# A change to a kernel

A Trainium2 kernel in Tile for eight cores. Each change is traced through the code before it is run; then its result is given, and at the end why.

## The inputs

From the reference program:

~~~python
D_MODEL = 2048
BATCH = 1
SEQ = 256
DEPTH = 1
D_FF = 5632
FFN_RES_SCALE = 0.5
FOURIER_WIDTH = D_MODEL // 2
FOURIER_GROUPS = 4
FOURIER_GROUP_DIM = FOURIER_WIDTH // FOURIER_GROUPS
LRU_WIDTH = D_MODEL // 2
LRU_HEADS = 8
LRU_HEAD_DIM = LRU_WIDTH // LRU_HEADS
LRU_C = 8.0
N_DIRECTIONS = 2
CONV_WIDTH = 4
CONV_PAD_LEFT = 2
CONV_PAD_RIGHT = CONV_WIDTH - 1 - CONV_PAD_LEFT
N_BRANCHES = 2
IN_WIDTH = FOURIER_WIDTH + 2 * LRU_WIDTH + N_BRANCHES * D_MODEL
RMS_EPS = 1e-6
kernel_name = 'hybrid_fnet_rglru_macaron_encoder'
_drawn_inputs = setup_float32
def setup_float32(seed: int = 0) -> dict:
    key = jax.random.key(0)
    ks = jax.random.split(key, 24)
    L, D, F = DEPTH, D_MODEL, D_FF
    H, Hd = LRU_HEADS, LRU_HEAD_DIM
    def nrm(k, shape, fan_in):
        return jax.random.normal(k, shape, jnp.float32) * (fan_in ** -0.5)
    def gain(k, shape):
        return 1.0 + 0.01 * jax.random.normal(k, shape, jnp.float32)
    def bias(k, shape):
        return 0.01 * jax.random.normal(k, shape, jnp.float32)
    a_c = jax.random.uniform(ks[14], (L, N_DIRECTIONS, H, Hd), jnp.float32, 0.9, 0.999)
    s_lam = a_c ** (1.0 / LRU_C)
    lru_lambda = jnp.log(s_lam) - jnp.log1p(-s_lam)
    return {
        'x': jax.random.normal(ks[0], (BATCH, SEQ, D), jnp.float32),
        'ffn1_norm': gain(ks[1], (L, D)),
        'ffn1_w_gate': nrm(ks[2], (L, D, F), D),
        'ffn1_w_up': nrm(ks[3], (L, D, F), D),
        'ffn1_w_down': nrm(ks[4], (L, F, D), F),
        'mix_norm': gain(ks[5], (L, D)),
        'w_in': nrm(ks[6], (L, D, IN_WIDTH), D),
        'b_gates': bias(ks[7], (L, N_BRANCHES, D)),
        'conv_w': nrm(ks[8], (L, CONV_WIDTH, LRU_WIDTH), CONV_WIDTH),
        'conv_b': bias(ks[9], (L, LRU_WIDTH)),
        'lru_wa': nrm(ks[10], (L, N_DIRECTIONS, H, Hd, Hd), Hd),
        'lru_ba': bias(ks[11], (L, N_DIRECTIONS, H, Hd)),
        'lru_wx': nrm(ks[12], (L, N_DIRECTIONS, H, Hd, Hd), Hd),
        'lru_bx': bias(ks[13], (L, N_DIRECTIONS, H, Hd)),
        'lru_lambda': lru_lambda,
        'proj_a': nrm(ks[15], (L, FOURIER_WIDTH, D), FOURIER_WIDTH),
        'proj_b': nrm(ks[16], (L, LRU_WIDTH, D), LRU_WIDTH),
        'w_out': nrm(ks[17], (L, D, D), D),
        'ffn2_norm': gain(ks[18], (L, D)),
        'ffn2_w_gate': nrm(ks[19], (L, D, F), D),
        'ffn2_w_up': nrm(ks[20], (L, D, F), D),
        'ffn2_w_down': nrm(ks[21], (L, F, D), F),
        'final_norm': gain(ks[22], (D,)),
    }
def setup_float32(seed=0):
    import zlib
    import numpy as np
    out = dict(_drawn_inputs(seed))
    spreads = {}
    factors = {'ffn1_norm': 8.0,
     'mix_norm': 23.437,
     'b_gates': 46.238,
     'lru_ba': 64.0,
     'lru_bx': 53.038,
     'ffn2_norm': 63.893,
     'final_norm': 32.016,
     'conv_b': 8.0}
    for name, (base, spread) in spreads.items():
        noise = np.random.default_rng([zlib.crc32(name.encode()), seed]).standard_normal(out[name].shape)
        drawn = base * np.exp(spread * noise) if base else spread * noise
        out[name] = __import__('jax').numpy.asarray(drawn.astype(out[name].dtype))
    for name, factor in factors.items():
        out[name] = (out[name] * factor).astype(out[name].dtype)
    return out
def setup_inputs():
    return {k: jnp.asarray(v).astype(jnp.bfloat16) for k, v in setup_float32(0).items()}
~~~

## The kernel

This version passes the check below. Lines that stand in the diff are not repeated here, as marked.

~~~python
import numpy as np
from concourse import mybir, bass
from concourse.masks import make_identity
BF = mybir.dt.bfloat16
F32 = mybir.dt.float32
AF = mybir.ActivationFunctionType
OP = mybir.AluOpType
AX = mybir.AxisListType
ET = mybir.EngineType
G8 = [list(range(8))]
D = 2048
P = 128
T = 256
F = 704
EPS = 1e-6
def input_shard_spec():
    s = ("core_a", "core_b", "hbm")
    spec = {k: (None, None, s) for k in (
        "ffn1_w_gate", "ffn1_w_up", "ffn1_w_down", "ffn2_w_gate", "ffn2_w_up", "ffn2_w_down",
        "proj_a", "proj_b", "w_out", "b_gates", "conv_w")}
    for k in ("lru_wa", "lru_wx"):
        spec[k] = (None, None, s, None, None)
    for k in ("lru_ba", "lru_bx", "lru_lambda"):
        spec[k] = (None, None, s, None)
    for k in ("mix_norm", "ffn2_norm", "conv_b"):
        spec[k] = (None, s)
    spec["final_norm"] = (s,)
    return spec
def _dft():
    n = np.arange(256)
    ang = 2.0 * np.pi * ((n[:, None] * n[None, :]) % 256) / 256.0
    c = (np.cos(ang) / 16.0).astype(np.float32)
    s = (np.sin(ang) / 16.0).astype(np.float32)
    return c, s
def kernel(tc, ins, outs):
    nc = tc.nc
    V, S, PE, PO, SP = nc.vector, nc.scalar, nc.tensor, nc.gpsimd, nc.sync
    pid = nc.partition_id()
    import ml_dtypes
    c, s = _dft()
    cs_np = np.concatenate([c, s], axis=1).astype(ml_dtypes.bfloat16)
    cg_np = np.stack([c, -s], axis=0).astype(ml_dtypes.bfloat16)
    cs_dram = nc.inline_tensor(cs_np, name="dft_seq")
    cg_dram = nc.inline_tensor(cg_np, name="dft_grp")
    from contextlib import ExitStack
# ... lines 46 to 52 stand in the diff
        ps = pool("ps", bufs=6, space=bass.MemoryType.PSUM)
        pt = pool("pt", bufs=2, space=bass.MemoryType.PSUM)
        tmp = pool("tmp", bufs=2)
        ep_cm = tc.tile_pool(name="early", bufs=1)
        ep = ep_cm.__enter__()
        def mm(shape=(P, 512), dt=F32):
            return ps.tile([P, 512], F32, name="mm", tag="mm")
        xn = ep.tile([P, 2, D], BF, name="xn")
        junkt = wp.tile([P, 2, D], BF, name="junk", tag="wi")
        junk, junk2 = junkt[:, 0, :], junkt[:, 1, :]
        xv = ins["x"][0].rearrange("(t p) c -> p t c", p=P)
        for q in range(4):
# ... lines 65 to 70 stand in the diff
        V.tensor_copy(idb[:], idf[:])
        onf = cst.tile([P, P], F32, name="onf")
        V.memset(onf[:], 1.0)
        onb = cst.tile([P, 1], BF, name="onb")
# ... lines 75 to 81 stand in the diff
                tc.add_manual_dep(b.ins, wq[-4].ins.name,
# ... lines 83 to 88 stand in the diff
            g, u = wv(pre + "_w_gate"), wv(pre + "_w_up")
            g1 = wp.tile([P, 16, 2, 384], BF, name="gu_a", tag="gu_a")
            g2 = wp.tile([P, 16, 704], BF, name="gu_b", tag="gu_b")
            for k in range(0, 16, 2):
                wdma(out=g1[:, k:k + 2, 0, :], in_=g[:, k:k + 2, 0:384])
                wdma(out=g1[:, k:k + 2, 1, :], in_=u[:, k:k + 2, 0:384])
            for k in range(0, 16, 2):
                wdma(out=g2[:, k:k + 2, 0:320], in_=g[:, k:k + 2, 384:704])
                wdma(out=g2[:, k:k + 2, 384:704], in_=u[:, k:k + 2, 384:704])
            return g1, g2
        def tail_copy(g2):
# ... lines 100 to 106 stand in the diff
            for j in (0, 1, 2):
                for h in (0, 4):
                    wdma(out=d[:, j, h:h + 4, :], in_=w[j * 128:j * 128 + 128, h:h + 4, :])
            wdma(out=dt_tail[0:64, :, :], in_=w[640:704, :, :])
            for j in (3, 4):
                for h in (0, 4):
                    wdma(out=d[:, j, h:h + 4, :], in_=w[j * 128:j * 128 + 128, h:h + 4, :])
            return d
        gu1 = load_gu("ffn1")
        dn1 = load_down("ffn1", "dn")
        H1 = [rp.tile([P, 8, 256], BF, name=f"h1_{j}", tag=f"h{j}") for j in range(6)]
        X1 = [rp.tile([P, 8, 2, 128], BF, name=f"x1_{h}", tag=f"xg{h}") for h in range(2)]
        Q1 = [rp.tile([P, 8], F32, name=f"q1_{h}", tag=f"q{h}") for h in range(2)]
        YF = rp.tile([P, 8, 256], BF, name="yf", tag="y0")
        YB = rp.tile([P, 8, 256], BF, name="yb", tag="y1")
        MG = [rp.tile([P, 8, 2, 128], BF, name=f"mg{h}", tag=f"mg{h}") for h in range(2)]
        pg = pt.tile([P, 512], F32, name="tr", tag="tr")
        pgb = pg[:].bitcast(BF)
        PE.transpose(pgb[:, 0:16], g1row[:, :], idb[0:16, 0:16])
# ... lines 126 to 133 stand in the diff
                    k = 2 * k2 + kk
# ... lines 135 to 173 stand in the diff
            wdma(out=wi[:, k:k + 8, OZR:OZR + 128], in_=win[:, k:k + 8, bass.ds(pid * 128 + 1024, 128)])
        for k in range(0, 16, 4):
            wdma(out=wi[:, k:k + 4, OZF:OZF + 256], in_=win[:, k:k + 4, bass.ds((pid // 2) * 256, 256)])
        for k in (0, 8):
            wdma(out=wi[:, k:k + 8, OZG:OZG + 128], in_=win[:, k:k + 8, bass.ds(pid * 128 + 2048, 128)])
        for b in range(2):
            for k in range(0, 16, 4):
                wdma(out=wi[:, k:k + 4, OGT + b * 256:OGT + b * 256 + 256],
                             in_=win[:, k:k + 4, bass.ds(pid * 256 + 3072 + b * 2048, 256)])
        def rstd_of(q, n):
            v = tmp.tile([P, 2], F32, name="rv", tag="rv")
            V.tensor_scalar(v[:, 0:n], q, 1.0 / D, EPS, OP.mult, OP.add)
            r = cst.tile([P, 2], F32, name=f"rs{len(rs_list)}", tag=f"rs{len(rs_list)}")
            PO.tensor_tensor(r[:, 0:n], v[:, 0:n], mhalf[:, 0:n], OP.pow)
            rs_list.append(r)
            return r
        rs_list = []
        def bcast_rows(r, cols, R, offs):
            t_ = pt.tile([P, 512], F32, name="tr", tag="tr")
            for i, (cc_, o) in enumerate(zip(cols, offs)):
                dg = tmp.tile([P, P], F32, name="dg", tag="dg")
                V.tensor_scalar_mul(dg[:], idf[:], r[:, cc_:cc_ + 1])
                PE.matmul(t_[:, i * 128:i * 128 + 128], lhsT=onf[:], rhs=dg[:], start=(i == 0), stop=(i == len(cols) - 1))
            V.tensor_copy(R[:, offs[0]:offs[0] + 128 * len(cols)], t_[:, 0:128 * len(cols)])
        r0 = rstd_of(q0[:, 0:2], 2)
        R1 = cst.tile([P, T], F32, name="R1")
        def gu_evac(pst, R, n, dst):
            b = tmp.tile([P, 2, 256], F32, name="gus", tag="gus")
            V.tensor_tensor(b[:, :, 0:n], pst, R.unsqueeze(1).to_broadcast([P, 2, n]), OP.mult)
            sg = tmp.tile([P, 256], F32, name="sg", tag="sg")
            S.activation(sg[:, 0:n], b[:, 0, 0:n], AF.Silu)
            V.tensor_tensor(dst, sg[:, 0:n], b[:, 1, 0:n], OP.mult)
        def tail_evac(pst, R, n, dst):
            b = tmp.tile([P, 2, 256], F32, name="gus", tag="gus")
            V.tensor_tensor(b[0:64, 0, 0:n], pst[0:64], R[0:64], OP.mult)
            V.tensor_tensor(b[0:64, 1, 0:n], pst[64:128], R[64:128], OP.mult)
# ... lines 210 to 215 stand in the diff
        cc = cc_cm.__enter__()
        semi = [0]
        def ag(dst, src, pat="R p f -> S p R f"):
            sem = cc.sems[semi[0]]
# ... lines 220 to 233 stand in the diff
        tail_copy(gu1[1])
        def gu1_tile(m):
            pm_ = mm()
            for k in range(16):
                for w in range(2):
                    PE.matmul(pm_[:, w * 256:w * 256 + 256], lhsT=gu1[1][:, k, w * 384 + (m - 3) * 128:w * 384 + (m - 2) * 128], rhs=xT[:, k, :],
                              start=(k == 0 and w == 0), stop=(k == 15 and w == 1))
            gu_evac(pm_[:].rearrange("p (w t) -> p w t", w=2), R1[:], T, hl[:, m, :])
            ag(H1[m][:], hl[:, m, :])
        gu1_tile(3)
        tl = mm()
        for k in range(16):
            PE.matmul(tl[:, 0:256], lhsT=gu1[1][:, k, 256:384], rhs=xT[:, k, :], start=(k == 0), stop=(k == 15))
        tail_evac(tl[:, 0:256], R1[:], T, hl[:, 5, :])
        ag(H1[5][:], hl[:, 5, :])
        pps = pt.tile([P, 512], F32, name="tr", tag="tr")
        ppsb = pps[:].bitcast(BF)
        PE.transpose(ppsb[:, 0:32], prow[:, :], idb[0:32, 0:32])
        pm = cst.tile([P, 32], F32, name="pm")
        V.tensor_copy(pm[:], ppsb[:, 0:32])
        def par(name, i=0, n=1):
            return pm[:, rows[name] + i:rows[name] + i + n]
        hb = cst.tile([P, 8], F32, name="hb")
        V.tensor_scalar_mul(hb[:, 0:4], par("bg", 0, 4), 0.5)
        V.tensor_scalar_mul(hb[:, 4:6], par("ba", 0, 2), 0.5)
        V.tensor_scalar_mul(hb[:, 6:8], par("bx", 0, 2), 0.5)
        sp4 = cst.tile([P, 4], F32, name="sp4")
        S.activation(sp4[:, 2:4], par("lam", 0, 2), AF.Softplus, scale=-1.0)
        V.tensor_scalar_mul(sp4[:, 0:2], sp4[:, 2:4], -4.0)
        V.tensor_scalar_mul(sp4[:, 2:4], sp4[:, 2:4], 4.0)
        xres = cst.tile([P, 2, T], F32, name="xres", tag="xres")
        t_ = pt.tile([P, 512], F32, name="tr", tag="tr")
        tb = t_[:].bitcast(BF)
        for dt in range(2):
            for t in range(2):
                PE.transpose(tb[:, dt * 256 + t * 128:dt * 256 + t * 128 + 128], xr[:, t, dt * 128:(dt + 1) * 128], idb[:])
        S.activation(xres[:].rearrange("p a b -> p (a b)"), tb[:, 0:512], AF.Copy)
        gu1_tile(4)
        gu2 = load_gu("ffn2")
        def dweight(d, j, r, lo, n):
            if j < 5:
                return d[:, j, r, lo:lo + n]
            return dt_tail[:, r, lo:lo + n]
        JO = (0, 1, 2, 3, 5, 4)
        x1 = cst.tile([P, 2, T], F32, name="x1")
        x2 = cst.tile([P, 2, T], F32, name="x2")
        def finish_shard(acc, half, res, xnew, gname, nm):
            hs = slice(half * 128, half * 128 + 128)
            a3 = acc[:, 0:256].rearrange("p (d t) -> p d t", d=2)
            V.scalar_tensor_tensor(xnew[:, :, hs], a3, 0.5, res[:, :, hs], OP.mult, OP.add)
            xg = tmp.tile([P, 2, 128], BF, name="xg", tag="xg")
            V.tensor_scalar_mul(xg[:, 0, :], xnew[:, 0, hs], par(gname, 0))
            S.activation(xg[:, 1, :], xnew[:, 1, hs], AF.Copy, scale=par(gname, 1))
            sq = tmp.tile([P, 2, 128], BF, name="sq", tag="sq")
            S.activation(sq[:], xnew[:, :, hs], AF.Square)
            return xg, sq
        def ssq_mm(sq):
            t_ = pt.tile([P, 512], F32, name="tr", tag="tr")
            for dt in range(2):
                PE.matmul(t_[:, 0:1], lhsT=sq[:, dt, :], rhs=onb[:], start=(dt == 0), stop=(dt == 1))
            qs = tmp.tile([P, 1], F32, name="qs", tag="qs")
            V.tensor_copy(qs[:], t_[:, 0:1])
            return qs
        def q_to_rstd(q):
            v = tmp.tile([P, 1], F32, name="qv", tag="qv")
            V.reduce_sum(v[:], q[:], axis=AX.X)
            return rstd_of(v[:], 1)
        def down_t(d, H, half, mid=None):
            acc = mm()
            n = 0
            for j in JO:
                for r in range(8):
                    for dt in range(2):
                        PE.matmul(acc[:, dt * 128:dt * 128 + 128], lhsT=dweight(d, j, r, dt * 128, 128),
                                  rhs=H[j][:, r, half * 128:half * 128 + 128],
                                  start=(n == 0), stop=(n == 95))
                        n += 1
                        if mid and n == mid[0]:
                            mid[1]()
            return acc
        acc = down_t(dn1, H1, 0)
        xgA, sqA = finish_shard(acc, 0, xres, x1, "gm", "a")
        ag(X1[0][:], xgA[:], "R p d t -> S p R d t")
        st = {}
        def midA():
            qs = ssq_mm(sqA)
            ag(Q1[0][:], qs[:], "R p f -> S p (R f)")
        acc = down_t(dn1, H1, 1, (32, midA))
        xgB, sqB = finish_shard(acc, 1, xres, x1, "gm", "b")
        ag(X1[1][:], xgB[:], "R p d t -> S p R d t")
        rA = q_to_rstd(Q1[0])
        RM = cst.tile([P, T], F32, name="RM")
        ep_cm.__exit__(None, None, None)
        lp = pool("late", bufs=1)
        def acts(h, k):
            return X1[h][:, k // 2, k % 2, :]
        pj = wp.tile([P, 32, 256], BF, name="pj", tag="dn")
        for k in (0, 4):
            wdma(out=pj[:, k:k + 4, :], in_=wv("proj_a")[:, k:k + 4, :])
        for k in (0, 4):
            wdma(out=pj[:, 8 + k:12 + k, :], in_=wv("proj_b")[:, k:k + 4, :])
        for k in range(0, 16, 4):
            wdma(out=pj[:, 16 + k:20 + k, :], in_=wv("w_out")[:, k:k + 4, :])
        zr = lp.tile([P, T + 3], F32, name="zr")
        V.memset(zr[:, 0:2], 0.0)
        V.memset(zr[:, T + 2:T + 3], 0.0)
        zf = lp.tile([P, 2, 256], BF, name="zf")
        zg = lp.tile([P, T], F32, name="zg")
        tg = lp.tile([P, 4, T], BF, name="tg")
        rsm = {}
        def proj_w(acc, sl, off, h, n=128):
            for k in range(16):
                PE.matmul(acc[:, sl:sl + n], lhsT=wi[:, k, off:off + n], rhs=acts(h, k), start=(k == 0), stop=(k == 15))
        def z_rec(h):
            a = mm()
            proj_w(a, 0, OZR, h)
            return a
        def z_rec_ev(a, h):
            V.tensor_tensor(zr[:, 2 + h * 128:130 + h * 128], a[:, 0:128], RM[:, h * 128:h * 128 + 128], OP.mult)
        def z_four(h, r):
            a = mm()
            for k in range(16):
                PE.matmul(a[:, 0:256], lhsT=acts(h, k), rhs=wi[:, k, OZF:OZF + 256], start=(k == 0), stop=(k == 15))
            S.activation(zf[:, h, :], a[:, 0:256], AF.Copy, scale=r[:, 0:1])
        def z_gelu(h):
# ... lines 359 to 385 stand in the diff
        va = lp.tile([P, T], F32, name="va")
        V.tensor_scalar(va[:], zr[:, 0:T], par("cw", 0), par("cb"), OP.mult, OP.add)
        vb = lp.tile([P, T], F32, name="vb")
        V.scalar_tensor_tensor(vb[:], zr[:, 1:T + 1], par("cw", 1), va[:], OP.mult, OP.add)
        V.scalar_tensor_tensor(va[:], zr[:, 2:T + 2], par("cw", 2), vb[:], OP.mult, OP.add)
# ... lines 391 to 396 stand in the diff
        for dct in range(2):
            PE.matmul(gi[:, dct * 256:dct * 256 + 256], lhsT=lw[:, 2 + dct, :], rhs=v16[:], start=(dct == 0), stop=(dct == 1))
        tr_ = lp.tile([P, 2, T], F32, name="tr_")
# ... lines 400 to 428 stand in the diff
            a = mm()
            for t in range(2):
                PE.matmul(a[:], lhsT=zf[:, t, jt * 128:jt * 128 + 128], rhs=cs[:, t, :], start=(t == 0), stop=(t == 1))
            if jt == 0:
# ... lines 433 to 447 stand in the diff
        for z in range(2):
            for jt in range(2):
                PE.matmul(a[:, 0:256], lhsT=cg[:, z, jt, :], rhs=AB[:, jt, z * 256:z * 256 + 256], start=(n == 0), stop=(n == 3))
                n += 1
# ... lines 452 to 470 stand in the diff
            V.tensor_tensor(ml[:], m[:, 0:2, :], m[:, 2:4, :], OP.add)
            ag(MG[h][:], ml[:], "R p d t -> S p R d t")
        def outp(h):
            a = mm()
            n = 0
            for k in range(16):
                for dt in range(2):
                    PE.matmul(a[:, dt * 128:dt * 128 + 128], lhsT=pj[:, 16 + k, dt * 128:dt * 128 + 128],
# ... lines 479 to 486 stand in the diff
            t_ = rp.tile([P, 2, 8, 128], BF, name=f"h2_{j}", tag=f"h{j}")
            for h in range(2):
                H2[h][j] = t_[:, h]
        X2 = [rp.tile([P, 8, 2, 128], BF, name=f"x2_{h}", tag=f"xg{h}") for h in range(2)]
        Q2 = [rp.tile([P, 8], F32, name=f"q2_{h}", tag=f"q{h}") for h in range(2)]
        X3 = [rp.tile([P, 8, 256], BF, name=f"x3_{h}", tag=f"y{h}") for h in range(2)]
        Q3 = [rp.tile([P, 8], F32, name=f"q3_{h}", tag=f"qq{h}") for h in range(2)]
        cc_cm = tc.collective(replica_groups=G8, shared_outs=[H2[0][j] for j in range(6)] + [H2[1][j] for j in range(6)] + [t[:] for t in X2 + Q2 + X3 + Q3],
                              sems=20, stream="s2")
        cc = cc_cm.__enter__()
        semi[0] = 0
        acc = outp(0)
        xgA, sqA = finish_shard(acc, 0, x1, x2, "g2", "a")
        ag(X2[0][:], xgA[:], "R p d t -> S p R d t")
        acc = outp(1)
        qs = ssq_mm(sqA)
        ag(Q2[0][:], qs[:], "R p f -> S p (R f)")
        xgB, sqB = finish_shard(acc, 1, x1, x2, "g2", "b")
        ag(X2[1][:], xgB[:], "R p d t -> S p R d t")
        rA = q_to_rstd(Q2[0])
        RF = cst.tile([P, T], F32, name="RF")
        x2n = cst.tile([P, 2, 256], F32, name="x2n", tag="xres")
        hl2 = cst.tile([P, 2, 6, 128], BF, name="hl2", tag="hl")
        V.memset(hl2[64:128, :, 5, :], 0.0)
        def gu2_tile(h, m):
            pm_ = mm()
            for k in range(16):
                for w in range(2):
                    lt = gu2[0][:, k, w, m * 128:(m + 1) * 128] if m < 3 else gu2[1][:, k, w * 384 + (m - 3) * 128:w * 384 + (m - 2) * 128]
                    PE.matmul(pm_[:, w * 128:w * 128 + 128], lhsT=lt, rhs=X2[h][:, k // 2, k % 2, :],
                              start=(k == 0 and w == 0), stop=(k == 15 and w == 1))
            return pm_
        def gu2_ev(pm_, h, m):
            hs = slice(h * 128, h * 128 + 128)
            gu_evac(pm_[:, 0:256].rearrange("p (w t) -> p w t", w=2), RF[:, hs], 128, hl2[:, h, m, :])
            ag(H2[h][m], hl2[:, h, m, :])
        def gu2_tail(h):
            hs = slice(h * 128, h * 128 + 128)
            t_ = mm()
            for k in range(16):
                PE.matmul(t_[:, 0:128], lhsT=gu2[1][:, k, 256:384], rhs=X2[h][:, k // 2, k % 2, :], start=(k == 0), stop=(k == 15))
            tail_evac(t_[:, 0:128], RF[:, hs], 128, hl2[:, h, 5, :])
            ag(H2[h][5], hl2[:, h, 5, :])
# ... lines 530 to 556 stand in the diff
            for j in JO:
                for r in range(8):
                    PE.matmul(a[:, 0:256], lhsT=H2[h][j][:, r, :], rhs=dweight(dn2, j, r, 0, 256), start=(n == 0), stop=(n == 47))
                    n += 1
            return a
        ot = wp.tile([P, 2, 8, 256], BF, name="ot", tag="dn")
        for h in range(2):
            a = down_n(h)
            x3 = tmp.tile([P, 256], F32, name="x3", tag="x3")
# ... lines 566 to 579 stand in the diff
~~~

## The check

Each version is built for the chip and then run in the instruction-level simulator with its race detector on. The run must end, and the outputs must be finite and agree with the reference within bounds. A version can fail by a data race, a semaphore race, a deadlock, NaN or inf, wrong values, a read of memory that it has not written, or a refusal by the build. The simulator fills memory that was never written with NaN and refuses most reads of bytes that still belong to an earlier tile. Tile gives a tile its slot at its first write; tiles of one tag take their slots in the order in which the code first writes them, while other ready work may be reordered; a deadlock over slots is found when the kernel is built.

## Change 1, to the kernel above

~~~diff
--- before.py
+++ after.py
@@ -46,7 +46,7 @@
     es = ExitStack()
     with es:
         pool = lambda name, **k: es.enter_context(tc.tile_pool(name=name, **k))
-        es.enter_context(tc.manual_schedule(engines={ET.PE, ET.SP, ET.Pool, ET.Activation}))
+        es.enter_context(tc.manual_schedule(engines={ET.PE, ET.SP, ET.Pool, ET.Activation, ET.DVE}))
         cst = pool("cst", bufs=1)
         wp = pool("wp", bufs=1)
         rp = pool("rp", bufs=1)
@@ -65,6 +65,8 @@
             SP.dma_start(out=xn[:, :, q * 512:(q + 1) * 512], in_=xv[:, :, q * 512:(q + 1) * 512])
         g1row = cst.tile([16, P], BF, name="g1row")
         S.dma_start(out=g1row[:], in_=ins["ffn1_norm"].rearrange("o (k p) -> (o k) p", p=P))
+        warm = cst.tile([P, 512], BF, name="warm")
+        V.memset(warm[:], 0.0)
         idf = cst.tile([P, P], F32, name="idf")
         make_identity(nc, idf[:])
         idb = cst.tile([P, P], BF, name="idb")
@@ -75,7 +77,10 @@
         V.memset(onb[:], 1.0)
         mhalf = cst.tile([P, 2], F32, name="mhalf")
         V.memset(mhalf[:], -0.5)
-        wq = []
+        m3 = [mm() for _ in range(3)]
+        for _ in range(14):
+            PE.matmul(m3[0][:], lhsT=warm[:, 0:128], rhs=warm[:], start=True, stop=True)
+        wq, small = [], []
         def wdma(out, in_):
             b = SP.dma_start(out=out, in_=in_)
             if len(wq) >= 4:
@@ -83,6 +88,38 @@
                                   mybir.DependencyInfo(mybir.DependencyClass.Sync, mybir.DependencyReason.DATA),
                                   reason="bounded queue")
             wq.append(b)
+            if small and len(wq) > 10:
+                small.pop(0)()
+        prow = cst.tile([32, P], BF, name="prow")
+        V.memset(prow[:], 0.0)
+        rows = {}
+        nrow = 0
+        def prm(name, ap, n):
+            nonlocal nrow
+            small.append(lambda o=prow[nrow:nrow + n, :], i=ap: SP.dma_start(out=o, in_=i))
+            rows[name] = nrow
+            nrow += n
+        prm("gm", ins["mix_norm"].rearrange("o (k p) -> (o k) p", p=P), 2)
+        prm("g2", ins["ffn2_norm"].rearrange("o (k p) -> (o k) p", p=P), 2)
+        prm("bg", ins["b_gates"][0].rearrange("b (k p) -> b k p", p=P), 4)
+        prm("cw", ins["conv_w"][0], 4)
+        prm("cb", ins["conv_b"][:, :], 1)
+        prm("ba", ins["lru_ba"][0, :, 0, :], 2)
+        prm("bx", ins["lru_bx"][0, :, 0, :], 2)
+        prm("lam", ins["lru_lambda"][0, :, 0, :], 2)
+        xr = ep.tile([P, 2, 256], BF, name="xr")
+        small.append(lambda: SP.dma_start(out=xr[:], in_=xv[:, :, bass.ds(pid * 256, 256)]))
+        lw = cst.tile([P, 4, P], BF, name="lw")
+        small.append(lambda: SP.dma_start(out=lw[:, 0:2, :], in_=ins["lru_wa"][0, :, 0].rearrange("d i j -> i d j")))
+        small.append(lambda: SP.dma_start(out=lw[:, 2:4, :], in_=ins["lru_wx"][0, :, 0].rearrange("d i j -> i d j")))
+        cs = cst.tile([P, 2, 512], BF, name="cs")
+        small.append(lambda: SP.dma_start(out=cs[:], in_=cs_dram[:, :].rearrange("(t p) f -> p t f", p=P)))
+        cg = cst.tile([P, 2, 2, P], BF, name="cg")
+        for z in range(2):
+            small.append(lambda z=z: SP.dma_start(out=cg[:, z], in_=cg_dram[z].rearrange("(t p) f -> p t f", p=P)[:, :, bass.ds((pid % 2) * 128, 128)]))
+        gF = cst.tile([P, 256], BF, name="gF")
+        small.append(lambda: SP.dma_start(out=gF[:], in_=ins["final_norm"][:].unsqueeze(0).to_broadcast([P, 256])))
+        win = ins["w_in"][0].rearrange("(k p) f -> p k f", p=P)
         def wv(name):
             return ins[name][0].rearrange("(k p) f -> p k f", p=P)
         def load_gu(pre):
@@ -100,7 +137,6 @@
             for k in (0, 8):
                 PO.tensor_copy(g2[:, k:k + 8, 320:384], g2[:, k:k + 8, 640:704])
         dt_tail = cst.tile([P, 8, 256], BF, name="dt_tail")
-        V.memset(dt_tail[64:128], 0.0)
         def load_down(pre, tag):
             w = ins[pre + "_w_down"][0].rearrange("(r f) c -> f r c", f=F)
             d = wp.tile([P, 5, 8, 256], BF, name="dwn", tag=tag)
@@ -126,8 +162,11 @@
         g1T = cst.tile([P, 16], F32, name="g1T")
         V.tensor_copy(g1T[:], pgb[:, 0:16])
         xT = ep.tile([P, 16, T], BF, name="xT")
-        for k2 in range(8):
-            t_ = pt.tile([P, 512], F32, name="tr", tag="tr")
+        def x_pair(k2):
+            if k2 % 5 < 2:
+                t_ = pt.tile([P, 512], F32, name="tr", tag="tr")
+            else:
+                t_ = mm()
             tb = t_[:].bitcast(BF)
             for kk in range(2):
                 for t in range(2):
@@ -135,39 +174,23 @@
                     PE.transpose(tb[:, kk * 256 + t * 128:kk * 256 + t * 128 + 128], xn[:, t, k * 128:(k + 1) * 128], idb[:])
             V.tensor_scalar_mul(xT[:, 2 * k2, :], tb[:, 0:256], g1T[:, 2 * k2:2 * k2 + 1])
             S.activation(xT[:, 2 * k2 + 1, :], tb[:, 256:512], AF.Copy, scale=g1T[:, 2 * k2 + 1:2 * k2 + 2])
+        def gu3(ks):
+            for k in ks:
+                for m in range(3):
+                    for w in range(2):
+                        PE.matmul(m3[m][:, w * 256:w * 256 + 256], lhsT=gu1[0][:, k, w, m * 128:(m + 1) * 128], rhs=xT[:, k, :],
+                                  start=(k == 0 and w == 0), stop=(k == 15 and w == 1))
+        for k2 in range(4):
+            x_pair(k2)
+        gu3(range(0, 4))
+        x_pair(4)
+        x_pair(5)
+        gu3(range(4, 8))
+        x_pair(6)
+        x_pair(7)
         q0 = cst.tile([P, 2], F32, name="q0")
         S.activation(junk, xn[:, 0, :], AF.Square, accum_out=q0[:, 0:1])
         V.scalar_tensor_tensor(junk2, xn[:, 1, :], 1.0, xn[:, 1, :], OP.mult, OP.mult, accum_out=q0[:, 1:2])
-        prow = cst.tile([32, P], BF, name="prow")
-        V.memset(prow[:], 0.0)
-        rows = {}
-        nrow = 0
-        def prm(name, ap, n):
-            nonlocal nrow
-            S.dma_start(out=prow[nrow:nrow + n, :], in_=ap)
-            rows[name] = nrow
-            nrow += n
-        prm("gm", ins["mix_norm"].rearrange("o (k p) -> (o k) p", p=P), 2)
-        prm("g2", ins["ffn2_norm"].rearrange("o (k p) -> (o k) p", p=P), 2)
-        prm("bg", ins["b_gates"][0].rearrange("b (k p) -> b k p", p=P), 4)
-        prm("cw", ins["conv_w"][0], 4)
-        prm("cb", ins["conv_b"][:, :], 1)
-        prm("ba", ins["lru_ba"][0, :, 0, :], 2)
-        prm("bx", ins["lru_bx"][0, :, 0, :], 2)
-        prm("lam", ins["lru_lambda"][0, :, 0, :], 2)
-        xr = ep.tile([P, 2, 256], BF, name="xr")
-        S.dma_start(out=xr[:], in_=xv[:, :, bass.ds(pid * 256, 256)])
-        lw = cst.tile([P, 4, P], BF, name="lw")
-        S.dma_start(out=lw[:, 0:2, :], in_=ins["lru_wa"][0, :, 0].rearrange("d i j -> i d j"))
-        S.dma_start(out=lw[:, 2:4, :], in_=ins["lru_wx"][0, :, 0].rearrange("d i j -> i d j"))
-        cs = cst.tile([P, 2, 512], BF, name="cs")
-        S.dma_start(out=cs[:], in_=cs_dram[:, :].rearrange("(t p) f -> p t f", p=P))
-        cg = cst.tile([P, 2, 2, P], BF, name="cg")
-        for z in range(2):
-            S.dma_start(out=cg[:, z], in_=cg_dram[z].rearrange("(t p) f -> p t f", p=P)[:, :, bass.ds((pid % 2) * 128, 128)])
-        gF = cst.tile([P, 256], BF, name="gF")
-        S.dma_start(out=gF[:], in_=ins["final_norm"][:].unsqueeze(0).to_broadcast([P, 256]))
-        win = ins["w_in"][0].rearrange("(k p) f -> p k f", p=P)
         wi = wp.tile([P, 16, 1024], BF, name="wi", tag="wi")
         OZR, OZF, OZG, OGT = 0, 128, 384, 512
         for k in (0, 8):
@@ -210,6 +233,7 @@
             sg = tmp.tile([P, 256], F32, name="sg", tag="sg")
             S.activation(sg[0:64, 0:n], b[0:64, 0, 0:n], AF.Silu)
             V.tensor_tensor(dst[0:64], sg[0:64, 0:n], b[0:64, 1, 0:n], OP.mult)
+        V.memset(dt_tail[64:128], 0.0)
         hl = cst.tile([P, 6, T], BF, name="hl", tag="hl")
         V.memset(hl[64:128, 5, :], 0.0)
         cc_cm = tc.collective(replica_groups=G8, shared_outs=[t[:] for t in H1 + X1 + Q1 + [YF, YB] + MG], sems=14)
@@ -220,14 +244,9 @@
             semi[0] += 1
             inc = cc.remote_dma_broadcast_einops(dst, src, remote_sem=sem, repeat=pat)
             cc.wait_inc(sem, inc, acquire=[dst])
-        m3 = [mm() for _ in range(3)]
-        for k in range(16):
-            for m in range(3):
-                for w in range(2):
-                    PE.matmul(m3[m][:, w * 256:w * 256 + 256], lhsT=gu1[0][:, k, w, m * 128:(m + 1) * 128], rhs=xT[:, k, :],
-                              start=(k == 0 and w == 0), stop=(k == 15 and w == 1))
-            if k == 11:
-                bcast_rows(r0, (0, 1), R1, (0, 128))
+        gu3(range(8, 14))
+        bcast_rows(r0, (0, 1), R1, (0, 128))
+        gu3(range(14, 16))
         for m in range(3):
             gu_evac(m3[m][:].rearrange("p (w t) -> p w t", w=2), R1[:], T, hl[:, m, :])
             ag(H1[m][:], hl[:, m, :])
@@ -359,27 +378,29 @@
             a = mm()
             proj_w(a, 0, OZG, h)
             V.tensor_tensor(zg[:, h * 128:h * 128 + 128], a[:, 0:128], RM[:, h * 128:h * 128 + 128], OP.mult)
-        def gates(h):
-            hs = slice(h * 128, h * 128 + 128)
-            a = mm()
-            for g in range(4):
+        def gates_mm(a, h, gs):
+            for g in gs:
                 for k in range(16):
                     PE.matmul(a[:, g * 128:g * 128 + 128], lhsT=wi[:, k, OGT + g * 128:OGT + g * 128 + 128], rhs=acts(h, k),
                               start=(k == 0 and g == 0), stop=(k == 15 and g == 3))
+        def gates_ev(a, h):
+            hs = slice(h * 128, h * 128 + 128)
             b = tmp.tile([P, 4, 128], F32, name="gb", tag="gus")
             V.tensor_tensor(b[:], a[:].rearrange("p (g t) -> p g t", g=4), RM[:, hs].unsqueeze(1).to_broadcast([P, 4, 128]), OP.mult)
             for g in range(4):
                 S.activation(tg[:, g, hs], b[:, g, :], AF.Tanh, scale=0.5, bias=hb[:, g:g + 1])
         a0 = z_rec(0)
+        qs = ssq_mm(sqB)
+        ag(Q1[1][:], qs[:], "R p f -> S p (R f)")
+        z_four(0, rA)
         bcast_rows(rA, (0,), RM, (0,))
         z_rec_ev(a0, 0)
-        qs = ssq_mm(sqB)
-        ag(Q1[1][:], qs[:], "R p f -> S p (R f)")
+        g0 = mm()
+        z_gelu(0)
+        gates_mm(g0, 0, (0, 1))
+        a1 = z_rec(1)
         rB = q_to_rstd(Q1[1])
-        z_four(0, rA)
-        z_gelu(0)
-        a1 = z_rec(1)
-        gates(0)
+        gates_mm(g0, 0, (2, 3))
         bcast_rows(rB, (0,), RM, (128,))
         z_rec_ev(a1, 1)
         z_four(1, rB)
@@ -391,6 +412,8 @@
         V.scalar_tensor_tensor(vb[:], zr[:, 3:T + 3], par("cw", 3), va[:], OP.mult, OP.add)
         v16 = lp.tile([P, T], BF, name="v16")
         V.tensor_copy(v16[:], vb[:])
+        dum = cst.tile([P, 2], F32, name="dum")
+        S.activation(dum[:], mhalf[:], AF.Exp)
         gr, gi = mm(), mm()
         for dct in range(2):
             PE.matmul(gr[:, dct * 256:dct * 256 + 256], lhsT=lw[:, dct, :], rhs=v16[:], start=(dct == 0), stop=(dct == 1))
@@ -400,29 +423,32 @@
         ti_ = lp.tile([P, 2, T], F32, name="ti_")
         th = lp.tile([P, 2, T], F32, name="th")
         al = lp.tile([P, 2, T], F32, name="al")
-        for dct in range(2):
-            S.activation(tr_[:, dct, :], gr[:, dct * 256:dct * 256 + 256], AF.Tanh, scale=0.5, bias=hb[:, 4 + dct:5 + dct])
-        for dct in range(2):
-            S.activation(th[:, dct, :], tr_[:, dct, :], AF.Tanh, scale=sp4[:, 2 + dct:3 + dct], bias=sp4[:, 2 + dct:3 + dct])
-        for dct in range(2):
-            S.activation(ti_[:, dct, :], gi[:, dct * 256:dct * 256 + 256], AF.Tanh, scale=0.5, bias=hb[:, 6 + dct:7 + dct])
-        for dct in range(2):
-            S.activation(al[:, dct, :], tr_[:, dct, :], AF.Exp, scale=sp4[:, dct:dct + 1], bias=sp4[:, dct:dct + 1])
-        w_ = tr_
-        V.tensor_tensor(w_[:], al[:], al[:], OP.mult)
-        V.scalar_tensor_tensor(w_[:], w_[:], 1.0, th[:], OP.add, OP.mult)
-        V.tensor_scalar_max(w_[:], w_[:], 1e-30)
-        sq_ = th
-        S.activation(sq_[:], w_[:], AF.Sqrt)
-        uv = ti_
-        V.scalar_tensor_tensor(uv[:], ti_[:], 1.0, vb[:].unsqueeze(1).to_broadcast([P, 2, T]), OP.add, OP.mult)
-        V.scalar_tensor_tensor(uv[:], uv[:], 0.5, sq_[:], OP.mult, OP.mult)
         h0 = lp.tile([P, T], F32, name="h0")
         h1 = lp.tile([P, T], F32, name="h1")
-        V.tensor_tensor_scan(h0[:], al[:, 0, :], uv[:, 0, :], 0.0, OP.mult, OP.add)
-        V.tensor_tensor_scan(h1[:, ::-1], al[:, 1, ::-1], uv[:, 1, ::-1], 0.0, OP.mult, OP.add)
-        yr = h0
-        V.tensor_tensor(yr[:], h0[:], h1[:], OP.add)
+        gq, gt = va, vb
+        gt2 = lp.tile([P, T], F32, name="gt2")
+        for d in range(2):
+            S.activation(tr_[:, d, :], gr[:, d * 256:d * 256 + 256], AF.Tanh, scale=0.5, bias=hb[:, 4 + d:5 + d])
+        for d in range(2):
+            S.activation(al[:, d, :], tr_[:, d, :], AF.Exp, scale=sp4[:, d:d + 1], bias=sp4[:, d:d + 1])
+            S.activation(th[:, d, :], tr_[:, d, :], AF.Tanh, scale=sp4[:, 2 + d:3 + d], bias=sp4[:, 2 + d:3 + d])
+        for d in range(2):
+            S.activation(ti_[:, d, :], gi[:, d * 256:d * 256 + 256], AF.Tanh, scale=0.5, bias=hb[:, 6 + d:7 + d])
+        for d in range(2):
+            V.tensor_tensor(tr_[:, d, :], al[:, d, :], al[:, d, :], OP.mult)
+            V.scalar_tensor_tensor(tr_[:, d, :], tr_[:, d, :], 1.0, th[:, d, :], OP.add, OP.mult)
+        for d in range(2):
+            S.activation(th[:, d, :], tr_[:, d, :], AF.Sqrt)
+        for d in range(2):
+            V.scalar_tensor_tensor(ti_[:, d, :], ti_[:, d, :], 1.0, vb[:], OP.add, OP.mult)
+        for d in range(2):
+            V.scalar_tensor_tensor(ti_[:, d, :], ti_[:, d, :], 0.5, th[:, d, :], OP.mult, OP.mult)
+            if d == 0:
+                V.tensor_tensor_scan(h0[:], al[:, 0, :], ti_[:, 0, :], 0.0, OP.mult, OP.add)
+            else:
+                V.tensor_tensor_scan(h1[:, ::-1], al[:, 1, ::-1], ti_[:, 1, ::-1], 0.0, OP.mult, OP.add)
+        V.tensor_tensor(h0[:], h0[:], h1[:], OP.add)
+        gates_ev(g0, 0)
         z_gelu(1)
         AB = lp.tile([P, 2, 512], BF, name="AB")
         for jt in range(2):
@@ -433,15 +459,15 @@
                 S.activation(AB[:, jt, :], a[:], AF.Copy)
             else:
                 V.tensor_copy(AB[:, jt, :], a[:])
-        gq = va
         V.tensor_tensor(gq[:], zg[:], zg[:], OP.mult)
         V.tensor_scalar(gq[:], gq[:], 0.044715, 1.0, OP.mult, OP.add)
         V.tensor_tensor(gq[:], gq[:], zg[:], OP.mult)
-        gt = vb
-        S.activation(gt[:], gq[:], AF.Tanh, scale=0.7978845608028654)
-        V.scalar_tensor_tensor(gt[:], gt[:], 1.0, zg[:], OP.add, OP.mult)
+        S.activation(gt2[:], gq[:], AF.Tanh, scale=0.7978845608028654)
+        V.scalar_tensor_tensor(gt2[:], gt2[:], 1.0, zg[:], OP.add, OP.mult)
         ybl = lp.tile([P, T], BF, name="ybl")
-        V.scalar_tensor_tensor(ybl[:], gt[:], 0.5, yr[:], OP.mult, OP.mult)
+        V.scalar_tensor_tensor(ybl[:], gt2[:], 0.5, h0[:], OP.mult, OP.mult)
+        g1 = mm()
+        gates_mm(g1, 1, (0, 1))
         yfl = lp.tile([P, T], BF, name="yfl")
         a = mm()
         n = 0
@@ -452,19 +478,22 @@
         S.activation(yfl[:], a[:, 0:256], AF.Copy)
         ag(YF[:], yfl[:])
         ag(YB[:], ybl[:])
-        gates(1)
+        gates_mm(g1, 1, (2, 3))
+        gates_ev(g1, 1)
         tail_copy(gu2[1])
         dn2 = load_down("ffn2", "wi")
-        def projs(h):
+        pj_ps = [mm(), mm()]
+        def proj_br(h, br):
             hs = slice(h * 128, h * 128 + 128)
-            a = mm()
-            n = 0
-            for src, base, o in ((YF, 0, 0), (YB, 8, 256)):
-                for ct in range(2):
-                    for r in range(8):
-                        PE.matmul(a[:, o + ct * 128:o + ct * 128 + 128], lhsT=pj[:, base + r, ct * 128:ct * 128 + 128],
-                                  rhs=src[:, r, hs], start=(n == 0), stop=(n == 31))
-                        n += 1
+            a = pj_ps[h]
+            src, base, o = ((YF, 0, 0), (YB, 8, 256))[br]
+            for ct in range(2):
+                for rr in range(8):
+                    PE.matmul(a[:, o + ct * 128:o + ct * 128 + 128], lhsT=pj[:, base + rr, ct * 128:ct * 128 + 128],
+                              rhs=src[:, rr, hs], start=(br == 0 and ct == 0 and rr == 0), stop=(br == 1 and ct == 1 and rr == 7))
+        def merge(h):
+            hs = slice(h * 128, h * 128 + 128)
+            a = pj_ps[h]
             m = tmp.tile([P, 4, 128], F32, name="mrg", tag="mrg")
             V.scalar_tensor_tensor(m[:], tg[:, :, hs], 1.0, a[:].rearrange("p (g t) -> p g t", g=4), OP.add, OP.mult)
             ml = tmp.tile([P, 2, 128], BF, name="ml", tag="ml")
@@ -479,8 +508,12 @@
                               rhs=MG[h][:, k // 2, k % 2, :], start=(n == 0), stop=(n == 31))
                     n += 1
             return a
-        projs(0)
-        projs(1)
+        proj_br(0, 0)
+        proj_br(1, 0)
+        proj_br(0, 1)
+        merge(0)
+        proj_br(1, 1)
+        merge(1)
         cc_cm.__exit__(None, None, None)
         H2 = [[None] * 6, [None] * 6]
         for j in range(6):
@@ -530,27 +563,26 @@
         p0 = gu2_tile(0, 0)
         qs = ssq_mm(sqB)
         ag(Q2[1][:], qs[:], "R p f -> S p (R f)")
-        rB = q_to_rstd(Q2[1])
         p1 = gu2_tile(0, 1)
+        p2 = gu2_tile(0, 2)
         bcast_rows(rA, (0,), RF, (0,))
         gu2_ev(p0, 0, 0)
         gu2_ev(p1, 0, 1)
-        p2 = gu2_tile(0, 2)
+        gu2_ev(p2, 0, 2)
+        gu2_ev(gu2_tile(0, 3), 0, 3)
+        rB = q_to_rstd(Q2[1])
+        gu2_tail(0)
         bcast_rows(rB, (0,), RF, (128,))
-        gu2_ev(p2, 0, 2)
-        gu2_tail(0)
-        for m in (3, 4):
-            gu2_ev(gu2_tile(0, m), 0, m)
+        gu2_ev(gu2_tile(0, 4), 0, 4)
         for t in range(2):
             t_ = pt.tile([P, 512], F32, name="tr", tag="tr")
             for dt in range(2):
                 PE.transpose(t_[:, dt * 128:dt * 128 + 128], x2[:, dt, t * 128:t * 128 + 128], idf[:])
             V.tensor_copy(x2n[:, t, :], t_[:, 0:256])
-        for m in (0, 1, 2):
+        for m in (0, 1, 2, 3):
             gu2_ev(gu2_tile(1, m), 1, m)
         gu2_tail(1)
-        for m in (3, 4):
-            gu2_ev(gu2_tile(1, m), 1, m)
+        gu2_ev(gu2_tile(1, 4), 1, 4)
         def down_n(h):
             a = mm()
             n = 0
@@ -566,14 +598,16 @@
             V.scalar_tensor_tensor(x3[:], a[:, 0:256], 0.5, x2n[:, h, :], OP.mult, OP.add)
             x3g = tmp.tile([P, 256], BF, name="x3g", tag="x3g")
             V.tensor_tensor(x3g[:], x3[:], gF[:], OP.mult)
-            ag(X3[h][:], x3g[:])
             jk = tmp.tile([P, 256], BF, name="jk", tag="jk")
             qs = tmp.tile([P, 1], F32, name="qs3", tag="qs")
             S.activation(jk[:], x3[:], AF.Square, accum_out=qs[:])
             ag(Q3[h][:], qs[:], "R p f -> S p (R f)")
+            ag(X3[h][:], x3g[:])
             r = q_to_rstd(Q3[h])
             o = ot[:, h]
-            V.tensor_scalar_mul(o[:, 0:5, :], X3[h][:, 0:5, :], r[:, 0:1])
-            S.activation(o[:, 5:8, :], X3[h][:, 5:8, :], AF.Copy, scale=r[:, 0:1])
-            SP.dma_start(out=outs[0][0, h * 128:h * 128 + 128, :], in_=o.rearrange("p a b -> p (a b)"))
+            ov = outs[0][0, h * 128:h * 128 + 128, :].rearrange("p (a b) -> p a b", a=8)
+            V.tensor_scalar_mul(o[:, 0:4, :], X3[h][:, 0:4, :], r[:, 0:1])
+            SP.dma_start(out=ov[:, 0:4], in_=o[:, 0:4])
+            S.activation(o[:, 4:8, :], X3[h][:, 4:8, :], AF.Copy, scale=r[:, 0:1])
+            S.dma_start(out=ov[:, 4:8], in_=o[:, 4:8])
         cc_cm.__exit__(None, None, None)
~~~

### Trace

Step 1. The diff, in order.
- `ET.DVE` joins `manual_schedule`, so VectorE also runs in code order.
- New `warm` [128,512] bf16 in `cst`, with a memset.
- `m3` is taken early, and 14 warm-up matmuls write `m3[0]`.
- The parameter loads move from the ACT queue into the list `small`, popped by `wdma` on SP. `prow`, `xr`, `lw`, `cs`, `cg`, `gF` and `win` move up.
- The `dt_tail` memset moves down.
- `x_pair` uses `tr` or `mm` tiles, and `gu3` splits the first matmul loop.
- The gates split into `gates_mm`/`gates_ev`, with `g0` and `g1` held. Q1[1] is sent earlier.
- New `dum` [128,2] in `cst`. The LRU maths goes per direction, the 1e-30 clamp goes, and `gt2` [128,256] F32 joins `lp`.
- `projs` splits into `proj_br`/`merge`, with `pj_ps`.
- The gu2 order changes, Q3 is sent before X3, and the output is split over SP and ACT.

Step 2. Do the popped loads all get issued before their readers? `prm` gives 8 entries, then `xr` 1, `lw` 2, `cs` 1, `cg` 2, `gF` 1: 15. `if small and len(wq) > 10` first fires on call 11. `load_gu("ffn1")` makes 32 calls, so calls 11 to 25 empty the list, long before `PE.transpose(ppsb[:, 0:32], prow[:, :], ...)`. The lambdas bind `o`, `i` and `z` as defaults. `V.memset(prow[:], 0.0)` is traced first and needs nothing from SP, so SP's wait on it ends.

Step 3. PSUM slots of tag `mm`, six. First writes: `m3[0]` (warm-up), pairs 2 and 3 (`k2 % 5` is 2, 3), `m3[1]`, `m3[2]`, pair 4; six in all. Pair 7 needs a seventh and takes the slot of pair 2, whose readers are one VectorE and one ScalarE copy already queued. The code order on PE is pairs 0-3, `gu3(0..3)`, pairs 4-5, `gu3(4..7)`, pairs 6-7. k=7 needs pair 3, already done, and k=15 needs pair 7, also done. No cycle.

Step 4. Do the warm-up values leak into `m3[0]`? The real group opens with `start=(k == 0 and w == 0)`. By the Trainium skill's PSUM page such a matmul clears the bank's written bits and overwrites, and the w=1 columns then find clear bits. `warm` is memset before its read. Clean.

Step 5. `dt_tail`: SP writes [0:64], and the later memset writes [64:128]. The partner rows `hl[64:128, 5, :]` are memset just after. Nothing unwritten is read.

Step 6. `g0` across the late phase. First writes: a0, z_four(0), z_gelu(0), g0, a1, z_four(1), then z_gelu or gr/gi. g0 stays until `gates_ev(g0, 0)`, after the scans. a0 is read by `z_rec_ev(a0, 0)` and freed early, as are z_four(0) and z_gelu(0), so gr and gi find slots. The accumulation start is on g=0, k=0 only, and groups 2 and 3 land on clear bits of the same bank. `g1` and `pj_ps` have their own banks, and `proj_br` starts with `br == 0 and ct == 0 and rr == 0` and stops at br 1, ct 1, rr 7. No deadlock appears.

Step 7. VectorE in code order against remote data: `q_to_rstd(Q1[1])` blocks VectorE until all cores have sent. Each core's send needs `V.tensor_copy(qs[:], ...)` in `ssq_mm(sqB)`, earlier in the same order. Q2[1] likewise is sent before `p1`, and its reduction comes after the fourth tile. The semaphore counts hold: 6+2+2+2+2 = 14, and 12+2+2+2+2 = 20.

Step 8. The removed clamp: is sqrt given a negative? The operand is (al²+1)·th, with th = tanh(s·tr + s), s = 4·softplus > 0 and tr ≥ -1. At tr = -1 the argument is 0, giving sqrt(0). No NaN follows. The overwrites of `tr_` and `th` come after their printed readers, and Tile tracks such hazards. `vb` is only read from there on.

Step 9. Output split: `ov[:, 0:4]` and `ov[:, 4:8]` are disjoint, and each DMA follows its own producer of those columns. `dum` is written from the memset `mhalf`.

Step 10. Space. The growth is `warm` 1024, `gt2` 1024 and `dum` 8 (32 padded). Every tile is printed, so the total can be formed. Bytes per partition, small tiles at 32:
- `cst`: g1row 256, warm 1024, idf 512, idb 256, onf 512, dt_tail 4096, g1T 64, prow 256, lw 1024, cs 2048, cg 1024, gF 512, R1 1024, hl 3072, pm/hb/sp4 176, xres/x1/x2 6144, RM/RF 2048 = 24048. Eleven small ones (onb, mhalf, q0, dum, seven `rs`) add 352: 24400.
- `wp`: gu_a 24576, gu_b 22528, dn 20480, wi 32768 = 100352.
- `rp`: h0-h5 24576, xg 8192, y 8192, mg 8192, q/qq 128 = 49280.
- `tmp`: dg 512, gus 2048, sg 1024, xg 512, sq 512, mrg 2048, ml 512, x3 1024, x3g 512, jk 512, three small 96 = 9312, twice 18624.
- Sum before the last pool: 192656. `ep` (8192+8192+1024 = 17408) fits and is closed before `lp` opens.
- `lp`: zr 1056, zf 1024, zg 1024, tg 2048, va/vb 2048, v16 512, tr_/ti_/th/al 8192, h0/h1 2048, gt2 1024, AB 2048, ybl/yfl 1024 = 22048.
- Total: 214704.

Step 11. Against the limit: the Trainium skill's SBUF page gives 224 KiB active on trn2, less 16 KiB of DMA descriptor scratch, about 208 KiB, which is 212992 bytes. Before the change the sum is 214704 - 2080 = 212624, which fits with 368 bytes over. That agrees with a passing build and with the tag sharing (`junk` in `wi`, `x2n` in `xres`). After it, `lp` needs 22048 where 20336 remain: 1712 bytes too many. Dropping the padding recovers under 500 bytes and does not close the gap. Only a smaller scratch reservation would, and no printed line sets one.

Step 12. Weighing. The ordering, PSUM groups, semaphores and numerics hold on the printed lines; the riskiest of these, the early `m3[0]` warm-up, is closed by its `start` flag. What remains is the space of the `late` pool, which is met at build time on every schedule. The forecast is a refusal by the build for lack of SBUF, with real doubt over whether the full 16 KiB scratch is reserved here.

Verdict before the run: the build refuses it (chance of passing: 42 in 100).

### Result

The version was refused by the build.

~~~text
ValueError: Not enough space for pool "late" with 21.53125 kb per partition, max_allocated=0 in MemoryType.SB. There was 19.6875 kb per partition left
Pool allocated at kernel.py:56
~~~

## Trying a fix

Steps 10 and 11 found this fault. The pool "late" wants 21.53125 kb, the trace's 22048 bytes, and 19.6875 kb, 20160 bytes, is left. A repair must supply 1888 bytes: `warm` suits `ep`, which closes first, and `gt2` can take `gt`, the dead `vb`.

~~~diff
--- before.py
+++ after.py
@@ -66,5 +66,5 @@
         g1row = cst.tile([16, P], BF, name="g1row")
         S.dma_start(out=g1row[:], in_=ins["ffn1_norm"].rearrange("o (k p) -> (o k) p", p=P))
-        warm = cst.tile([P, 512], BF, name="warm")
+        warm = ep.tile([P, 512], BF, name="warm")
         V.memset(warm[:], 0.0)
         idf = cst.tile([P, P], F32, name="idf")
@@ -427,5 +427,5 @@
         h1 = lp.tile([P, T], F32, name="h1")
         gq, gt = va, vb
-        gt2 = lp.tile([P, T], F32, name="gt2")
+        gt2 = gt
         for d in range(2):
             S.activation(tr_[:, d, :], gr[:, d * 256:d * 256 + 256], AF.Tanh, scale=0.5, bias=hb[:, 4 + d:5 + d])
~~~

`late` falls to 21024 bytes, and the space left rises to 21184, so 160 bytes stay over. `ep` grows to 18432 and fits there. The Tanh that writes `gt2` follows the last read of `vb`, in the `ti_` products, and Tile orders that pair, as the passing kernel did with `gt = vb`. The margin is thin, and the refusal may have hidden a slot deadlock or a numeric fault in the reordered code; steps 3, 6 and 8 speak against these. Chance of passing: 80 in 100.

The patched version passed the check.

The run confirms that the pools now fit and that no second fault stops the build or the simulation; the patched version was not run on a chip. The patch cures the fault and gives up only the separate `gt2` buffer: the Tanh reads `gq`, which VectorE writes after its last read of `vb`, so the reuse adds no wait of substance. Neither hunk was run alone; by the arithmetic, each alone leaves 864 bytes missing.

## Why change 1 failed

A pool must fit in the bytes per partition still free when it is allocated, as the message states. Before the change, without `warm`, `dum` and `gt2`, the last pool needed 21024 bytes with 21216 free, so the kernel above fitted by 192 bytes. Its `gt` reused `vb`, and no warm-up tile lay in `cst`, which stays allocated throughout.

On a chip. The build refuses this version, so no program exists and nothing reaches a chip.

The trace in hindsight. The forecast was right, decided by steps 10 and 11.

Step 10: "pm/hb/sp4 176" is 192 at its own 32-byte padding, so the printed tiles outside `lp` sum to 192672, not "192656", and the total is 214720, not "214704".

Step 11: "20336 remain" is 20160 by the message; "1712 bytes too many" is 1888; "368 bytes over" is 192. Against 212992 the message implies 192832 bytes in use, so 160 are not located in the printed tiles.

The doubt over the 16 KiB scratch is nearly settled: the free space lies 160 bytes from what the corrected sum leaves under that limit, and 176 from what the trace's own sum leaves. The refused build tested none of steps 2 to 9. The patched version, which keeps the code they argue about apart from the places of `warm` and `gt2`, passed, which bears out their finding of no further fault.

To carry over. When a change adds a tile to a pool, add up the bytes per partition of all pools that are alive together with it, at each point where a pool is opened. Here a margin of 192 bytes was overrun by two 1 KiB tiles and one small one.
